# A change to a kernel

A Trainium2 kernel in Tile. Each change is traced through the code before it is run; then its result is given, and at the end why.

## The inputs

From the reference program:

~~~python
D_MODEL = 1024
BATCH = 1
SEQ = 2048
DEPTH = 1
D_SSM = D_MODEL // 2
SSM_GROUP = 16
N_SSM_GROUPS = D_SSM // SSM_GROUP
SSM_STATE = 64
DT_MIN = 0.001
DT_MAX = 0.1
D_CONV = D_MODEL // 2
CONV_WIDTH = 31
N_BRANCH = 2
SPLITS = [D_SSM, D_SSM + D_CONV, D_SSM + 2 * D_CONV, D_SSM + 2 * D_CONV + D_MODEL]
D_IN = D_SSM + 2 * D_CONV + N_BRANCH * D_MODEL
N_GROUPS = 4
N_EXP_PER_GROUP = 8
N_EXPERTS = N_GROUPS * N_EXP_PER_GROUP
TOP_K_INNER = 2
D_FF_EXPERT = D_MODEL // 4
ROW_BLOCK = 128
LN_EPS = 1e-5
ALPHA = (2.0 * DEPTH) ** 0.25
BETA = (8.0 * DEPTH) ** -0.25
kernel_name = "hybrid_s5_conformer_hmoe_deepnorm"
~~~

The reference program's inputs, by name, type and shape:

~~~text
x: float32 [1, 2048, 1024]
w_in: float32 [1, 1024, 3584]
b_in: float32 [1, 3584]
lam_re: float32 [1, 32, 64]
lam_im: float32 [1, 32, 64]
log_dt: float32 [1, 32]
ssm_b_re: float32 [1, 32, 64, 16]
ssm_b_im: float32 [1, 32, 64, 16]
ssm_c_re: float32 [1, 32, 16, 64]
ssm_c_im: float32 [1, 32, 16, 64]
ssm_d: float32 [1, 512]
w_glu: float32 [1, 512, 2048]
b_glu: float32 [1, 2048]
conv_w: float32 [1, 31, 1, 512]
conv_b: float32 [1, 512]
ln_c_g: float32 [1, 512]
ln_c_b: float32 [1, 512]
w_cout: float32 [1, 512, 1024]
b_cout: float32 [1, 1024]
w_out: float32 [1, 1024, 1024]
b_out: float32 [1, 1024]
ln1_g: float32 [1, 1024]
ln1_b: float32 [1, 1024]
w_route_group: float32 [1, 1024, 4]
b_route_group: float32 [1, 4]
w_route_expert: float32 [1, 1024, 32]
b_route_expert: float32 [1, 32]
w_gate: float32 [1, 32, 1024, 256]
w_up: float32 [1, 32, 1024, 256]
w_down: float32 [1, 32, 256, 1024]
ln2_g: float32 [1, 1024]
ln2_b: float32 [1, 1024]
~~~

## The kernel

This version passes the check below. Parts that the changes do not touch are left out, as marked.

~~~python
import math
from contextlib import ExitStack
import concourse.bass as bass
import concourse.tile as tile
from concourse import mybir
from concourse.bass import ds
from concourse._compat import with_exitstack
from concourse.masks import make_identity
F32 = mybir.dt.float32
F32R = mybir.dt.float32r
BF16 = mybir.dt.bfloat16
I32 = mybir.dt.int32
U32 = mybir.dt.uint32
AF = mybir.ActivationFunctionType
OP = mybir.AluOpType
AX = mybir.AxisListType
ET = mybir.EngineType
PSUM = bass.MemoryType.PSUM
DRAM = bass.MemoryType.DRAM
S = 2048
D = 1024
NS = 4
NT = 16
NE = 32
FF = 256
ALPHA = 2.0 ** 0.25
EPS = 1e-5
CAP = 2048
JB = 4
MAGIC = 12582912.0
RSQ = float(0x5F3759DF)
def dap(ap, offset, dims):
    return bass.AP(tensor=ap.tensor, offset=ap.offset + offset, ap=[list(d) for d in dims])
class K:
    pass
def _free(ap):
    n = 1
    for d in ap.shape[1:]:
        n *= d
    return n
class Clocked:
    def __init__(self, eng, cost):
        self.eng, self.cost, self.t = eng, cost, 0.0
    def __getattr__(self, name):
        f = getattr(self.eng, name)
        def call(*args, **kw):
            self.t += self.cost(name, args, kw)
            return f(*args, **kw)
        return call
def dve_cost(name, args, kw):
    n = _free(args[0])
    fast = name in ("tensor_scalar", "tensor_copy", "memset")
    ap = 0.06 if any(not isinstance(v, (int, float)) and _free(v) == 1 for v in args[2:4] if hasattr(v, "shape")) else 0.0
    return 0.16 + ap + n * (0.53e-3 if fast else 1.045e-3)
def pe_cost(name, args, kw):
    if name == "transpose":
        return 0.107
    n = max(_free(args[2]), 64)
    return n / 2400.0 * (4 if args[2].dtype == F32 else 1)
@with_exitstack
def layer(ctx, tc, a, out, dbg=None, upto="all"):
    nc = tc.nc
    A, G, SP = nc.scalar, nc.gpsimd, nc.sync
    V, PE = Clocked(nc.vector, dve_cost), Clocked(nc.tensor, pe_cost)
    dr = ctx.enter_context(tc.tile_pool(name="dr", bufs=1, space=DRAM))
    def dram(name, shape, dt=F32):
        if dbg is not None and name in dbg:
            return dbg[name]
        return dr.tile(shape, dt, name=name)
    cst = ctx.enter_context(tc.tile_pool(name="cst", bufs=1))
    big = ctx.enter_context(tc.tile_pool(name="big", bufs=1))
    wp = ctx.enter_context(tc.tile_pool(name="wp", bufs=1))
    ps = ctx.enter_context(tc.tile_pool(name="ps", bufs=1, space=PSUM))
    NBIG = 9
    def bigt(shape, dt, name):
        n = 1
        for d in shape[1:]:
            n *= d
        return big.tile(shape, dt, name=name, tag="big", bufs=NBIG)
    def pmm(shape, name="mm"):
        return ps.tile(shape, F32, name=name, tag="mm", bufs=4)
    def paux(shape, name="aux"):
        return ps.tile(shape, F32, name=name, tag="aux", bufs=4)
    ident = cst.tile([128, 128], F32, name="ident")
    make_identity(nc, ident[:])
    ones = cst.tile([128, 128], F32, name="ones")
    V.memset(ones, 1.0)
    onesm = cst.tile([128, 128], F32, name="onesm")
# ... lines 89 to 92 left out
    def fill(lead=-4.0):
        n = 0
        while bg and V.t < PE.t + lead:
            k = n % min(len(bg), 2 if bg[0].__name__ == 's5_constants' else 1)
            v = next(bg[k], "end")
            if v == "end":
                bg.pop(k)
            elif v == "wait":
                V.t = max(V.t, PE.t + lead)
            n += 1
    def drain():
        while bg:
            for _ in bg[0]:
                pass
            bg.pop(0)
    BI, BG, BC, CB, LG, LB = 0, 28, 44, 52, 56, 60
    cols = cst.tile([128, 64], F32, name="cols")
    cw = cst.tile([128, 124], F32, name="cw")
    def split(hi, lo, src, src2=None):
        A.activation(hi, src, AF.Copy)
        V.tensor_tensor(lo, src, hi.bitcast(F32), op=OP.subtract)
    def rsqrt(pool, dst, var, shape, tag):
        v = pool.tile(shape, F32, name="rs_v", tag=tag + "v")
        t = pool.tile(shape, F32, name="rs_t", tag=tag + "t")
        V.tensor_scalar(v, var, EPS, None, op0=OP.add)
        V.tensor_scalar(dst.bitcast(I32), v.bitcast(I32), -0.5, RSQ, op0=OP.mult, op1=OP.add)
        for _ in range(3):
            V.tensor_tensor(t, dst, dst, op=OP.mult)
            V.tensor_tensor(t, t, v, op=OP.mult)
            V.tensor_scalar(t, t, -0.5, 1.5, op0=OP.mult, op1=OP.add)
            V.tensor_tensor(dst, dst, t, op=OP.mult)
    class Wt:
        pass
    def wload(parts, nk):
        w = Wt()
        w.nk = nk
        w.raw = wp.tile([128, nk, 128], F32, name="wraw", tag="raw", bufs=1, padded_shape=[128, 8, 128])
        for src, k0 in parts:
            n = src.shape[0] // 128
            SP.dma_start(w.raw[:, k0:k0 + n, :], src.rearrange("(k p) c -> p k c", p=128))
        return w
    def wsplit(w):
        w.hi = wp.tile([128, w.nk, 128], F32R, name="whi", tag="hi", bufs=2, padded_shape=[128, 8, 128])
        w.lo = wp.tile([128, w.nk, 128], F32R, name="wlo", tag="lo", bufs=2, padded_shape=[128, 8, 128])
        split(w.hi, w.lo, w.raw)
    def mm3(p, wh, wl, xh, xl, first, last):
        PE.matmul(p, wh, xh, start=first, stop=False)
        PE.matmul(p, wh, xl, start=False, stop=False)
        PE.matmul(p, wl, xh, start=False, stop=last)
# ... lines 142 to 151 left out
    hd = dram("hd", [S, D])
    pctx = ExitStack()
    ev = pctx.enter_context(tc.tile_pool(name="ev", bufs=1, side="right"))
    p0 = ExitStack()
    P0 = p0.enter_context(tc.tile_pool(name="p0", bufs=1, side="right"))
    px = ExitStack()
    PX = px.enter_context(tc.tile_pool(name="px", bufs=1, side="right"))
    XH = [bigt([128, 8, 512], F32R, f"xh{s}") for s in range(NS)]
    XL = [bigt([128, 8, 512], F32R, f"xl{s}") for s in range(NS)]
    def win(m):
        return wload([(w_in[:, m * 128:(m + 1) * 128], 0)], 8)
    XT = {}
    def xfetch(i):
        XT[i] = PX.tile([128, D], F32, name="xt", bufs=3)
        SP.dma_start(XT[i], x[i * 128:(i + 1) * 128, :])
    def xturn(i, b):
        s, q = divmod(i, 4)
        xt = XT[i]
        pt = paux([128, 4, 128])
        for k in range(4):
            PE.transpose(pt[:, k, :], xt[:, (4 * b + k) * 128:(4 * b + k + 1) * 128], ident)
        hi = XH[s][:, 4 * b:4 * b + 4, q * 128:(q + 1) * 128]
        A.activation(hi, pt, AF.Copy)
        V.tensor_tensor(XL[s][:, 4 * b:4 * b + 4, q * 128:(q + 1) * 128], pt, hi.bitcast(F32), op=OP.subtract)
    def proj(w, s, between=None):
        p = pmm([128, 512])
        for k in range(8):
            if between is not None:
                between(k)
            mm3(p, w.hi[:, k, :], w.lo[:, k, :], XH[s][:, k, :], XL[s][:, k, :], k == 0, k == 7)
        return p
    xfetch(0)
    TILES = [8, 4, 9, 5, 10, 6, 11, 7, 0, 1, 2, 3] + list(range(12, 28))
    WQ = [win(TILES[0])]
    xfetch(1)
    xfetch(2)
    va = PX.tile([64, 128], F32, name="va")
    for r0, nm, n in ((BI, "b_in", 28), (BG, "b_glu", 16), (BC, "b_cout", 8), (CB, "conv_b", 4),
                      (LG, "ln_c_g", 4), (LB, "ln_c_b", 4)):
        SP.dma_start(va[r0:r0 + n, :], a[nm][0].rearrange("(r c) -> r c", c=128))
    vb = PX.tile([124, 128], F32, name="vb")
# ... lines 193 to 206 left out
    slot = [0]
    def later(k, f):
        late.append((slot[0] + k, f))
    def due():
        for e in [e for e in late if e[0] <= slot[0]]:
            late.remove(e)
            e[1]()
# ... lines 214 to 228 left out
    SG = {}
    def cb_evac(j):
        def f(s, p):
            SG[s] = ev.tile([128, 512], F32, name="sg", tag="ev", bufs=4)
            A.activation(SG[s], p, AF.Sigmoid, bias=cols[:, BI + 8 + j:BI + 9 + j])
        return f
    def ca_evac(j):
        def f(s, p):
            vt = SG.pop(s)
            V.scalar_tensor_tensor(vt, p, cols[:, BI + 4 + j:BI + 5 + j], vt, op0=OP.add, op1=OP.mult)
            G.dma_start(vd[j][:, 512 * s:512 * s + 512], vt)
        return f
    sp = pctx.enter_context(tc.tile_pool(name="sp", bufs=1))
    PWr = sp.tile([128, 16, 17], F32, name="PWr")
    PWi = sp.tile([128, 16, 17], F32, name="PWi")
    CTr = sp.tile([128, 16, 16], F32, name="CTr")
    CTi = sp.tile([128, 16, 16], F32, name="CTi")
    BB = sp.tile([128, 16, 2, 16], F32, name="BB")
    rho = sp.tile([128, 16], F32, name="rho")
    dsk = sp.tile([32, 16], F32, name="dsk")
    dmask = sp.tile([32, 16], F32, name="dmask")
    BD = [sp.tile([128, 2, 32], F32, name=f"BD{i}") for i in range(2)]
    def s5_constants():
        n = [0]
        def tmp(shape=None, dt=F32):
            n[0] += 1
            return P0.tile(shape or [128, 16], dt, name=f"t{n[0]}")
        lt = P0.tile([16, 2, 128], F32, name="lt")
        SP.dma_start(lt[:, 0, :], a["lam_re"][0].rearrange("(i t) p -> i (t p)", t=2))
        SP.dma_start(lt[:, 1, :], a["lam_im"][0].rearrange("(i t) p -> i (t p)", t=2))
        ld = P0.tile([16, 2], F32, name="ld")
        SP.dma_start(ld, a["log_dt"][0].rearrange("(i t) -> i t", t=2))
        lx = P0.tile([16, 2, 64], F32, name="lx")
# ... lines 262 to 266 left out
        l3 = P0.tile([128, 3, 16], F32, name="l3")
# ... lines 268 to 272 left out
        for ri, CT in ((0, CTr), (1, CTi)):
            nm = ("ssm_c_re", "ssm_c_im")[ri]
            for h in range(2):
                cl = P0.tile([128, 2, 64], F32, name="cl", bufs=2)
# ... lines 277 to 282 left out
        def vexp(dst, src):
            xc, kf, r, p, e = tmp(), tmp(), tmp(), tmp(), tmp(dt=I32)
            V.tensor_scalar(xc, src, -87.0, 88.0, op0=OP.max, op1=OP.min)
            V.tensor_scalar(kf, xc, 1.4426950408889634, MAGIC, op0=OP.mult, op1=OP.add)
            V.tensor_scalar(kf, kf, MAGIC, None, op0=OP.subtract)
            V.scalar_tensor_tensor(r, kf, -0.693359375, xc, op0=OP.mult, op1=OP.add)
            V.scalar_tensor_tensor(r, kf, 2.12194440e-4, r, op0=OP.mult, op1=OP.add)
            V.tensor_scalar(p, r, 1.0 / 5040.0, None, op0=OP.mult)
            for c in (1.0 / 720.0, 1.0 / 120.0, 1.0 / 24.0, 1.0 / 6.0, 0.5, 1.0):
                V.scalar_tensor_tensor(p, p, c, r, op0=OP.add, op1=OP.mult)
            V.tensor_scalar(e, kf, 127.0, 8388608.0, op0=OP.add, op1=OP.mult)
            V.scalar_tensor_tensor(dst, p, 1.0, e.bitcast(F32), op0=OP.add, op1=OP.mult)
# ... lines 295 to 298 left out
        V.tensor_tensor(t1, lr, dt, op=OP.mult)
        yield
        vexp(mag, t1)
        V.tensor_tensor(th, li, dt, op=OP.mult)
        yield
        kf, r, z, sn, cs = tmp(), tmp(), tmp(), tmp(), tmp()
        V.tensor_scalar(kf, th, 0.6366197723675814, MAGIC, op0=OP.mult, op1=OP.add)
        V.tensor_scalar(kf, kf, MAGIC, None, op0=OP.subtract)
# ... lines 307 to 309 left out
        V.tensor_tensor(z, r, r, op=OP.mult)
# ... lines 311 to 313 left out
        V.scalar_tensor_tensor(sn, sn, 1.0, r, op0=OP.add, op1=OP.mult)
# ... lines 315 to 318 left out
        V.tensor_scalar(cs, cs, 1.0, None, op0=OP.add)
        yield
        q, qa, qb = tmp(), tmp(), tmp()
        V.tensor_scalar(q, kf, 0.25, MAGIC, op0=OP.mult, op1=OP.add)
        V.tensor_scalar(q, q, MAGIC, None, op0=OP.subtract)
        V.scalar_tensor_tensor(q, q, -4.0, kf, op0=OP.mult, op1=OP.add)
        V.tensor_tensor(t1, q, q, op=OP.mult)
        V.tensor_scalar(t2, t1, 1.0, None, op0=OP.is_equal)
        V.tensor_tensor(qb, q, t2, op=OP.mult)
        V.tensor_scalar(qa, t1, -0.5, 1.0, op0=OP.mult, op1=OP.add)
        V.tensor_scalar(t2, t2, -1.0, 1.0, op0=OP.mult, op1=OP.add)
        V.tensor_tensor(qa, qa, t2, op=OP.mult)
        yield
        us, uc = tmp(), tmp()
        V.tensor_tensor(t1, qa, sn, op=OP.mult)
        V.tensor_tensor(t2, qb, cs, op=OP.mult)
        V.tensor_tensor(us, t1, t2, op=OP.add)
        V.tensor_tensor(t1, qa, cs, op=OP.mult)
        V.tensor_tensor(t2, qb, sn, op=OP.mult)
        V.tensor_tensor(uc, t1, t2, op=OP.subtract)
# ... lines 339 to 341 left out
        V.tensor_tensor(ar, mag, uc, op=OP.mult)
        V.tensor_tensor(ai, mag, us, op=OP.mult)
        yield
        am, fr, fi, den = tmp(), tmp(), tmp(), tmp()
        V.tensor_tensor(t1, lr, lr, op=OP.mult)
        V.tensor_tensor(den, li, li, op=OP.mult)
        V.tensor_tensor(den, den, t1, op=OP.add)
# ... lines 349 to 351 left out
        V.tensor_tensor(t1, am, lr, op=OP.mult)
        V.tensor_tensor(t2, ai, li, op=OP.mult)
        V.tensor_tensor(fr, t1, t2, op=OP.add)
        V.tensor_tensor(fr, fr, den, op=OP.mult)
        V.tensor_tensor(t1, ai, lr, op=OP.mult)
        V.tensor_tensor(t2, am, li, op=OP.mult)
        V.tensor_tensor(fi, t1, t2, op=OP.subtract)
        V.tensor_tensor(fi, fi, den, op=OP.mult)
        bl = P0.tile([128, 2, 16, 16], F32, name="bl")
        for ri, nm in ((0, "ssm_b_re"), (1, "ssm_b_im")):
# ... lines 362 to 364 left out
        def cmul(orr, oi, xr_, xi_, yr_, yi_, q1, q2):
            V.tensor_tensor(q1, xr_, yr_, op=OP.mult)
            V.tensor_tensor(q2, xi_, yi_, op=OP.mult)
            V.tensor_tensor(orr, q1, q2, op=OP.subtract)
            V.tensor_tensor(q1, xr_, yi_, op=OP.mult)
            V.tensor_tensor(q2, xi_, yr_, op=OP.mult)
            V.tensor_tensor(oi, q1, q2, op=OP.add)
        def bc(t, k):
            return t.unsqueeze(2).to_broadcast([128, 16, k])
# ... lines 374 to 381 left out
        V.tensor_tensor(rho, mag, mag, op=OP.mult)
        for _ in range(3):
# ... lines 384 to 391 left out
        zrow = PX.tile([32, 256], F32, name="zrow")
# ... lines 393 to 395 left out
        RT = p0.enter_context(tc.tile_pool(name="prt", bufs=1, side="right")).tile([128, 16, 2, 128], F32, name="RT")
# ... lines 397 to 431 left out
    CV = []
    bg.append(s5_constants())
    def xnext(s, k):
        i = 4 * (s + 1) + k // 2
        if i < NT:
            if k % 2 == 0 and i == 4:
                xfetch(4)
                xfetch(5)
            if k % 2 == 0 and i + 2 < NT:
                xfetch(i + 2)
            xturn(i, k % 2)
# ... lines 443 to 451 left out
    up = up_.enter_context(tc.tile_pool(name="up", bufs=1, side="right"))
    def u_evac(j):
        UT = up.tile([128, 16, 128], F32, name="ut", bufs=2)
        def f(s, p):
            o = UT[:, :, 32 * s:32 * s + 32].rearrange("p l c -> p c l")[:, :, ::-1]
            A.activation(o, p.rearrange("p (c l) -> p c l", l=16), AF.Identity, bias=cols[:, BI + j:BI + j + 1])
            if s == 3:
                for g in range(8):
                    A.dma_start(dap(ud[j], g * 32768, [[128, 16], [2048, 16], [1, 128]]), UT[16 * g:16 * g + 16])
        return f
# ... lines 462 to 464 left out
    ss = pctx.enter_context(tc.tile_pool(name="ss", bufs=1, side="right"))
    ST = {}
    def s5_a(i):
        st = ST[i] = K()
        CA = ss.tile([128, 2, 17, 16], F32, name="CA", bufs=2)
        st.CA = CA
        q1 = ss.tile([128, 17, 16], F32, name="q1")
        q2 = ss.tile([128, 17, 16], F32, name="q2")
# ... lines 473 to 476 left out
        V.tensor_tensor(q1, pr, cr, op=OP.mult)
        V.tensor_tensor(q2, pi, ci, op=OP.mult)
        V.tensor_tensor(CA[:, 0], q1, q2, op=OP.subtract)
        V.tensor_tensor(q1, pr, ci, op=OP.mult)
        V.tensor_tensor(q2, pi, cr, op=OP.mult)
        V.scalar_tensor_tensor(CA[:, 1], q1, -1.0, q2, op0=OP.mult, op1=OP.subtract)
        AB = ss.tile([128, 2, 16, 16], F32, name="AB")
# ... lines 484 to 488 left out
        V.tensor_tensor(u1, pr, br, op=OP.mult)
        V.tensor_tensor(u2, pi, bi, op=OP.mult)
        V.tensor_tensor(AB[:, 0], u1, u2, op=OP.subtract)
        V.tensor_tensor(u1, pr, bi, op=OP.mult)
        V.tensor_tensor(u2, pi, br, op=OP.mult)
# ... lines 494 to 499 left out
        ut = ss.tile([128, 2, 2, 128], F32, name="utl", bufs=1)
# ... lines 501 to 503 left out
        rc = ss.tile([128, 2, 128], F32, name="rc")
        SP.dma_start(rc.rearrange("p r c -> p (r c)"), rcd[i])
        st.rc = rc
    def s5_k(i):
        st = ST[i]
        pt = paux([128, 4, 128])
# ... lines 510 to 513 left out
        BT = ss.tile([128, 4, 128], F32, name="BT")
# ... lines 515 to 519 left out
        kt_ = ss.tile([32, 256], F32, name="kt")
        A.activation(kt_[:, 16:256], pk[:, 16:256], AF.Copy)
        def f():
            V.scalar_tensor_tensor(kt_[:, 0:16], dmask, dsk[:, i:i + 1], pk[:, 0:16], op0=OP.mult, op1=OP.add)
            G.dma_start(kd[i][:, 256:512], kt_)
            st.M0 = ss.tile([128, 2, 256], F32, name="M0", bufs=1)
            for par in range(2):
                SP.dma_start(st.M0[:, par, :], dap(kd[i], par * 16 * 512 + 144, [[16, 8], [512, 16], [1, 256]]))
        later(1, f)
    def s5_b(i):
# ... lines 530 to 537 left out
        def f():
            rcos = st.rc[:, 0:1, :].to_broadcast([128, 2, 128])
            rsin = st.rc[:, 1:2, :].to_broadcast([128, 2, 128])
            e1 = ss.tile([128, 2, 128], F32, name="e1")
            e2 = ss.tile([128, 2, 128], F32, name="e2")
            zz = ss.tile([128, 2, 128], F32, name="zz")
# ... lines 544 to 552 left out
            sx = ss.tile([128, 2, 129], F32, name="sx", bufs=2)
# ... lines 554 to 558 left out
    def s5_c(i):
        st = ST.pop(i)
        for par in range(2):
# ... lines 562 to 572 left out
            y1 = ss.tile([128, 2, 128], F32, name="y1", bufs=2)
            y2 = ss.tile([128, 2, 128], F32, name="y2", bufs=2)
            A.activation(y1, py, AF.Square)
            A.activation(y1, y1, AF.Identity, bias=onecol, scale=0.044715)
            def f(y1=y1, y2=y2, py=py):
                V.tensor_tensor(y2, y1, py, op=OP.mult)
                A.activation(y2, y2, AF.Sigmoid, scale=1.5957691216057308)
            def h(y1=y1, y2=y2, py=py, g=g):
                V.tensor_tensor(y1, y2, py, op=OP.mult)
                G.dma_start(dap(yd[g // 8], (g % 8) * 32768, [[128, 128], [16384, 2], [1, 128]]), y1)
            later(1, f)
            later(2, h)
    def g_evac(m):
        def f(s, p):
            gt = ev.tile([128, 512], F32, name="gt", tag="ev", bufs=4)
            A.activation(gt, p, AF.Sigmoid, bias=cols[:, BI + 12 + m:BI + 13 + m])
            A.dma_start(gd[m][s], gt)
        return f
    def s5_step():
        k = slot[0] - base
        i, q = divmod(k, 4)
        if q == 0:
            if 1 <= i <= 16:
                s5_c(i - 1)
            if i < 16:
                later(0, lambda: s5_a(i))
        elif i < 16:
            (None, s5_k, s5_b, lambda i: None)[q](i)
# ... lines 601 to 605 left out
    for _ in range(3):
# ... lines 607 to 613 left out
    def wglu(m):
        return wload([(w_glu[:, m * 128:(m + 1) * 128], 0), (w_glu[:, D + m * 128:D + (m + 1) * 128], 4)], 8)
    def wcout(m):
        return wload([(w_cout[:, m * 128:(m + 1) * 128], 0)], 4)
    wq = [wglu(0)]
    YF = []
# ... lines 620 to 627 left out
    YT = []
    def ysplit(s):
        YT.append(bigt([128, 2, 4, 512], F32R, f"yt{s}"))
        for j in range(4):
            src = YF[j // 2][:, j % 2, :, 32 * s:32 * s + 32].rearrange("p l c -> p c l")
            hi = YT[s][:, 0, j, :].rearrange("p (c l) -> p c l", l=16)
            A.activation(hi, src, AF.Copy)
            V.tensor_tensor(YT[s][:, 1, j, :].rearrange("p (c l) -> p c l", l=16), src, hi.bitcast(F32),
                            op=OP.subtract)
    gx = ExitStack()
    gp = gx.enter_context(tc.tile_pool(name="gp", bufs=1, side="right"))
    M = {}
    def gload(m, s):
        g = gp.tile([128, 512], F32, name="gl", bufs=4)
        SP.dma_start(g, gd[m][s])
        return g
    def conv_norm(s):
        cs = gp.tile([128, 4, 512], F32, name="cs", bufs=1)
        q = gp.tile([128, 2, 512], F32, name="cq", bufs=1)
# ... lines 647 to 655 left out
        PE.matmul(pm, onesm, t, start=True, stop=True)
# ... lines 657 to 673 left out
        rs = gp.tile([128, 4], F32, name="rs")
# ... lines 675 to 680 left out
        PE.matmul(pr, ones, dg, start=True, stop=True)
# ... lines 682 to 694 left out
    def norms():
        for s in range(NS):
            yield from conv_norm(s)
    bg.append(norms())
    ysplit(0)
    for m in range(8):
        w = wq[m]
        for s in range(NS):
# ... lines 703 to 716 left out
            sb = gp.tile([128, 512], F32, name="sb", bufs=2)
# ... lines 718 to 724 left out
    def csplit(s):
        ct = bigt([128, 2, 4, 512], F32R, f"ct{s}")
        cr = gp.tile([128, 4, 512], F32, name="cr", tag="cs", bufs=1)
        SP.dma_start(cr, cn[s])
        for j in range(2):
            split(ct[:, 0, 2 * j:2 * j + 2, :], ct[:, 1, 2 * j:2 * j + 2, :], cr[:, 2 * j:2 * j + 2, :])
        CT2.append(ct)
# ... lines 732 to 753 left out
    rc_ = ctx.enter_context(tc.tile_pool(name="rcp", bufs=1))
    dx = ExitStack()
    dp = dx.enter_context(tc.tile_pool(name="dp", bufs=1, side="right"))
    acc = dram("acc", [S, D])
    td = dram("td", [NE * CAP, 2], I32)
    WO = []
    for q in range(4):
        wo = bigt([128, 2, 2, D], F32R, f"wo{q}")
        for k in range(2):
            raw = wp.tile([128, D], F32, name="wor", tag="raw", bufs=1, padded_shape=[128, 1024])
# ... lines 764 to 766 left out
    bout = dp.tile([128, D], F32, name="bout")
    SP.dma_start(bout, dap(a["b_out"], 0, [[0, 128], [1, D]]))
    R = {}
    def xres(i):
        R[i] = dp.tile([128, D], F32, name="R", bufs=3)
        SP.dma_start(R[i], x[i * 128:(i + 1) * 128, :])
    xres(0)
    g1 = dp.tile([128, D], F32, name="g1")
    b1 = dp.tile([128, D], F32, name="b1")
    SP.dma_start(g1, dap(a["ln1_g"], 0, [[0, 128], [1, D]]))
    SP.dma_start(b1, dap(a["ln1_b"], 0, [[0, 128], [1, D]]))
    wr = rc_.tile([128, 8, 40], F32, name="wr")
    G.memset(wr, 0.0)
    SP.dma_start(wr[:, :, 0:4], a["w_route_group"][0].rearrange("(k p) c -> p k c", p=128))
    SP.dma_start(wr[:, :, 8:40], a["w_route_expert"][0].rearrange("(k p) c -> p k c", p=128))
    br_ = rc_.tile([128, 40], F32, name="br_")
    G.memset(br_, -1e30)
    SP.dma_start(br_[:, 0:4], dap(a["b_route_group"], 0, [[0, 128], [1, 4]]))
    SP.dma_start(br_[:, 8:40], dap(a["b_route_expert"], 0, [[0, 128], [1, 32]]))
    fl = dp.tile([128, 128], I32, name="fl")
    G.memset(fl, 1 << 20)
    for q in range(8):
        SP.dma_start(td[q * 8192:(q + 1) * 8192, :].rearrange("(p r) c -> p (r c)", p=128), fl)
    tokid = rc_.tile([128, NT], I32, name="tokid")
    G.iota(tokid, pattern=[[128, NT]], base=0, channel_multiplier=1)
    io32 = rc_.tile([128, 32], F32, name="io32")
    G.iota(io32, pattern=[[1, 32]], base=0, channel_multiplier=0, allow_small_or_imprecise_dtypes=True)
    tri = rc_.tile([128, 128], BF16, name="tri")
    onb = rc_.tile([128, 128], BF16, name="onb")
    G.memset(onb, 1.0)
    G.affine_select(tri, onb, pattern=[[1, 128]], compare_op=OP.is_gt, fill=0.0, base=0, channel_multiplier=-1)
    ohs = rc_.tile([128, 32], BF16, name="ohs")
    G.memset(ohs, 0.0)
    cnt = rc_.tile([1, 33], I32, name="cnt")
    MH = {}
    def msplit(i):
        s, q = divmod(i, 4)
        mh = wp.tile([128, 8, 128], F32R, name="mh", tag="hi", bufs=2)
        ml = wp.tile([128, 8, 128], F32R, name="ml", tag="lo", bufs=2)
        split(mh, ml, M[s][:, :, 128 * q:128 * q + 128])
        MH[i] = (mh, ml)
    def outproj(i, h):
        mh, ml = MH[i]
        p = pmm([128, 512])
        for k in range(8):
            c = slice(512 * h, 512 * h + 512)
            wo = WO[k // 2]
            PE.matmul(p, mh[:, k, :], wo[:, 0, k % 2, c], start=k == 0, stop=False)
            PE.matmul(p, mh[:, k, :], wo[:, 1, k % 2, c], start=False, stop=False)
            PE.matmul(p, ml[:, k, :], wo[:, 0, k % 2, c], start=False, stop=k == 7)
        return p
    def norm(pool, R, g, b):
        st = pool.tile([128, 2, 6], F32, name="n_st", bufs=2)
        for h in range(2):
            V.bn_stats(st[:, h, :], R[:, 512 * h:512 * h + 512])
        mv = pool.tile([128, 2], F32, name="n_mv", bufs=2)
        V.bn_aggr(mv, st)
        rs = pool.tile([128, 1], F32, name="n_rs", bufs=2)
        rsqrt(pool, rs, mv[:, 1:2], [128, 1], "n_")
        nm = pool.tile([128, 1], F32, name="n_nm", bufs=2)
        V.scalar_tensor_tensor(nm, mv[:, 0:1], -1.0, rs, op0=OP.mult, op1=OP.mult)
        A.activation(R, R, AF.Identity, bias=nm, scale=rs)
        V.tensor_tensor(R, R, g, op=OP.mult)
        V.tensor_tensor(R, R, b, op=OP.add)
    def radd(i, h, p):
        V.tensor_tensor(R[i][:, 512 * h:512 * h + 512], R[i][:, 512 * h:512 * h + 512], p, op=OP.add)
    def hstore(i):
        SP.dma_start(hd[i * 128:(i + 1) * 128, :], R[i])
        ah = dp.tile([128, D], F32, name="ah", bufs=1)
        A.activation(ah, R[i], AF.Copy, scale=ALPHA)
        A.dma_start(acc[i * 128:(i + 1) * 128, :], ah)
    HT = {}
    def hturn(i):
        hT = HT[i] = dp.tile([128, 8, 128], F32, name="hT", bufs=1)
        for b in range(2):
            pt = paux([128, 4, 128])
            for k in range(4):
                PE.transpose(pt[:, k, :], R[i][:, (4 * b + k) * 128:(4 * b + k + 1) * 128], ident)
            A.activation(hT[:, 4 * b:4 * b + 4, :], pt, AF.Copy)
    PZ = {}
    def logits(i):
        hT = HT.pop(i)
        pz = PZ[i] = paux([128, 40])
        for k in range(8):
            PE.matmul(pz, hT[:, k, :], wr[:, k, :], start=k == 0, stop=k == 7)
    RT_ = {}
    def rtile(n, name, dt=F32):
        return dp.tile([128, n] if isinstance(n, int) else [128] + n, dt, name=name, bufs=2)
    def route1(i):
# ... lines 856 to 858 left out
        V.tensor_tensor(z, pz, br_, op=OP.add)
        m8, i8 = t(8, "r_m8"), t(8, "r_i8", U32)
        V.max(m8, z[:, 0:8])
        V.max_index(i8, m8, z[:, 0:8])
        gi, nm = t(1, "r_gi"), t(1, "r_nm")
        V.tensor_scalar(nm, m8[:, 0:1], -1.0, None, op0=OP.mult)
        V.tensor_copy(gi, i8[:, 0:1])
        sp_, sm_ = t(4, "r_sp"), t(4, "r_sm")
        A.activation(sp_, z[:, 0:4], AF.Sigmoid, bias=nm, scale=1.0)
        A.activation(sm_, z[:, 0:4], AF.Sigmoid, bias=m8[:, 0:1], scale=-1.0)
        oh4 = t(4, "r_oh4")
        V.tensor_scalar(oh4, io32[:, 0:4], gi, None, op0=OP.is_equal)
# ... lines 871 to 877 left out
        dv, gt = t(1, "r_dv"), t(2, "r_gt")
        V.tensor_tensor(dv, e8[:, 0:1], e8[:, 1:2], op=OP.subtract)
        A.activation(gt[:, 0:1], dv, AF.Sigmoid)
        A.activation(gt[:, 1:2], dv, AF.Sigmoid, scale=-1.0)
        ef = t(2, "r_ef")
        V.tensor_copy(ef, j8[:, 0:2])
        V.scalar_tensor_tensor(ef, gi.to_broadcast([128, 2]), 8.0, ef, op0=OP.mult, op1=OP.add)
# ... lines 885 to 890 left out
        V.tensor_tensor(sp_, sp_, sm_, op=OP.mult)
        pg = t(1, "r_pg")
        V.tensor_reduce(pg, sp_, axis=AX.X, op=OP.add)
        V.reciprocal(pg, pg)
        sd = t([2, 2], "r_sd", I32)
        V.tensor_scalar(sd[:, :, 1].bitcast(F32), gt, pg, None, op0=OP.mult)
        V.tensor_copy(sd[:, :, 0], tokid[:, i:i + 1].to_broadcast([128, 2]))
        RT_[i] = (ef, oh, ob, sd)
    def rank(i):
        ef, oh, ob, sd = RT_[i]
        pk = paux([128, 32])
        PE.matmul(pk, tri, ob, start=True, stop=False)
        PE.matmul(pk, onb, ohs, start=False, stop=True)
        PZ[i] = pk
    def route2(i):
        ef, oh, ob, sd = RT_.pop(i)
        pk = PZ.pop(i)
        V.tensor_tensor(ohs, ohs, ob, op=OP.add)
        V.tensor_tensor(oh, oh, pk.unsqueeze(1).to_broadcast([128, 2, 32]), op=OP.mult)
        rk = rtile(2, "r_rk")
        V.tensor_reduce(rk, oh, axis=AX.X, op=OP.add)
        sl = rtile(2, "r_sl", I32)
        V.scalar_tensor_tensor(sl, ef, float(CAP), rk, op0=OP.mult, op1=OP.add)
        for k in range(2):
            G.indirect_dma_start(out=td, out_offset=bass.IndirectOffsetOnAxis(ap=sl[:, k:k + 1], axis=0),
                                 in_=sd[:, k, :], in_offset=None)
    def xscale(i):
        V.scalar_tensor_tensor(R[i], R[i], ALPHA, bout, op0=OP.mult, op1=OP.add)
    msplit(0)
    xscale(0)
    P_ = {}
    for i in range(NT + 2):
        if i + 1 < NT:
            xres(i + 1)
        if i < NT:
            P_[i, 0] = outproj(i, 0)
        if 2 <= i + 1 and 0 <= i - 2:
            rank(i - 2)
        if 1 <= i <= NT:
# ... lines 930 to 940 left out
        if 1 <= i <= NT:
            hturn(i - 1)
            logits(i - 1)
            route1(i - 1)
    pc = paux([128, 32])
    PE.matmul(pc, onb, ohs, start=True, stop=True)
    V.tensor_copy(cnt[:, 0:32], pc[0:1, :])
    V.tensor_reduce(cnt[:, 32:33], pc[0:1, :], axis=AX.X, op=OP.max)
    dx.close()
    if upto == "R":
        return
    wg, wu, wd = a["w_gate"][0], a["w_up"][0], a["w_down"][0]
    ex = ExitStack()
    ep = ex.enter_context(tc.tile_pool(name="ep", bufs=1, side="right"))
    XB = []
    for i in range(2):
        xb = ep.tile([128, D], F32, name=f"xb{i}")
        G.memset(xb, 0.0)
        XB.append(xb)
    class Ex:
        def __init__(self, e):
            self.e = e
            self.n = 0
        def rows(self, w):
            e = self.e
            return (w[e] if isinstance(e, int) else w[ds(e, 1)][0]).rearrange("(k p) f -> p k f", p=128)
        def load_gu(self):
            self.raw = bigt([128, 8, 512], F32, "eraw")
            SP.dma_start(self.raw[:, :, 0:256], self.rows(wg))
            SP.dma_start(self.raw[:, :, 256:512], self.rows(wu))
        def load_dn(self):
            self.rd = ep.tile([128, 2, D], F32, name="erd", bufs=1)
            SP.dma_start(self.rd, self.rows(wd))
        def step(self, n=1):
            for _ in range(n):
                k = self.n
                if k >= 6:
                    return
                self.n += 1
                if k == 0:
                    self.gu = [bigt([128, 2, 4, 512], F32R, "egu") for _ in range(2)]
                    self.dn = bigt([128, 2, 2, D], F32R, "edn")
                if k < 4:
                    t, r = self.gu[k // 2], k % 2
                    split(t[:, 0, 2 * r:2 * r + 2, :], t[:, 1, 2 * r:2 * r + 2, :], self.raw[:, 2 * k:2 * k + 2, :])
                else:
                    split(self.dn[:, 0, k - 4, :], self.dn[:, 1, k - 4, :], self.rd[:, k - 4, :])
    nblk = [0]
    class Blk:
        pass
    ENG = [ET.PE, ET.Activation, ET.DVE, ET.Pool]
    ALL = ENG + [ET.SP]
    def blocks_of(e):
        c = nc.values_load(cnt[0:1, e:e + 1], engines=ENG, min_val=0, max_val=S)
        ix = ep.tile([128, JB, 2], I32, name="ix", bufs=3)
        SP.dma_start(ix, dap(td, e * CAP * 2, [[2, 128], [256, JB], [1, 2]]))
        bl = []
        for b in range(JB):
            o = Blk()
            o.e, o.b, o.ix = e, b, ix
            o.cond = ExitStack if b == 0 else (lambda b=b: tc.If(c > 128 * b))
            bl.append(o)
        return bl
    def gather(o):
        o.xb = XB[nblk[0] % 2]
        nblk[0] += 1
        with o.cond():
            G.indirect_dma_start(out=o.xb, out_offset=None, in_=hd,
                                 in_offset=bass.IndirectOffsetOnAxis(ap=o.ix[:, o.b, 0:1], axis=0),
                                 bounds_check=S - 1, oob_is_err=False)
    def turn(o):
        o.hi = wp.tile([128, 8, 128], F32R, name="bh", tag="hi", bufs=2)
        o.lo = wp.tile([128, 8, 128], F32R, name="bl_", tag="lo", bufs=2)
        pts = [paux([128, 4, 128]) for _ in range(2)]
        with o.cond():
            for b in range(2):
                for k in range(4):
                    PE.transpose(pts[b][:, k, :], o.xb[:, (4 * b + k) * 128:(4 * b + k + 1) * 128], ident)
        with o.cond():
            for b in range(2):
                A.activation(o.hi[:, 4 * b:4 * b + 4, :], pts[b], AF.Copy)
        with o.cond():
            for b in range(2):
                V.tensor_tensor(o.lo[:, 4 * b:4 * b + 4, :], pts[b], o.hi[:, 4 * b:4 * b + 4, :].bitcast(F32),
                                op=OP.subtract)
    def gateup(o, gu):
        p = o.p = pmm([128, 512])
        with o.cond():
            for k in range(8):
                t = gu[k // 4]
                PE.matmul(p, o.hi[:, k, :], t[:, 0, k % 4, :], start=k == 0, stop=False)
                PE.matmul(p, o.hi[:, k, :], t[:, 1, k % 4, :], start=False, stop=False)
                PE.matmul(p, o.lo[:, k, :], t[:, 0, k % 4, :], start=False, stop=k == 7)
    def act(o):
        hid = o.h = ep.tile([128, FF], F32, name="hid", bufs=2)
        with o.cond():
            A.activation(hid, o.p[:, 0:FF], AF.Silu)
        with o.cond():
            V.tensor_tensor(hid, hid, o.p[:, FF:2 * FF], op=OP.mult)
    def turnh(o):
        pt = paux([128, 2, 128])
        with o.cond():
            for k in range(2):
                PE.transpose(pt[:, k, :], o.h[:, 128 * k:128 * k + 128], ident)
        o.hh = ep.tile([128, 2, 128], F32R, name="hh", bufs=2)
        o.hl = ep.tile([128, 2, 128], F32R, name="hl", bufs=2)
        with o.cond():
            A.activation(o.hh, pt, AF.Copy)
        with o.cond():
            V.tensor_tensor(o.hl, pt, o.hh.bitcast(F32), op=OP.subtract)
    def down(o, dn):
        p = [pmm([128, 512]) for _ in range(2)]
        with o.cond():
            for h in range(2):
                c = slice(512 * h, 512 * h + 512)
                for k in range(2):
                    PE.matmul(p[h], o.hh[:, k, :], dn[:, 0, k, c], start=k == 0, stop=False)
                    PE.matmul(p[h], o.hh[:, k, :], dn[:, 1, k, c], start=False, stop=False)
                    PE.matmul(p[h], o.hl[:, k, :], dn[:, 0, k, c], start=False, stop=k == 1)
        y = ep.tile([128, D], F32, name="yy", bufs=2)
        wt = o.ix[:, o.b, 1:2].bitcast(F32)
        with o.cond():
            for h in range(2):
                A.activation(y[:, 512 * h:512 * h + 512], p[h], AF.Copy, scale=wt)
        with o.cond():
            G.indirect_dma_start(out=acc, out_offset=bass.IndirectOffsetOnAxis(ap=o.ix[:, o.b, 0:1], axis=0),
                                 in_=y, in_offset=None, bounds_check=S - 1, oob_is_err=False, compute_op=OP.add)
    W = [Ex(e) for e in range(NE)]
    W[0].load_gu()
    W[0].load_dn()
    W[0].step(6)
    W[1].load_gu()
    W[1].load_dn()
    blocks = blocks_of(0)
    gather(blocks[0])
    gather(blocks[1])
    turn(blocks[0])
    prev = None
    n = 0
    while n < len(blocks):
        o = blocks[n]
        nx = W[o.e + 1] if o.e + 1 < NE else None
        if o.b == 0:
            if nx is not None:
                blocks += blocks_of(o.e + 1)
            if o.e + 2 < NE:
                W[o.e + 2].load_gu()
        gateup(o, W[o.e].gu)
        if nx is not None and o.b == 0:
            nx.step(4)
        act(o)
        if n + 1 < len(blocks):
            turn(blocks[n + 1])
        if nx is not None and o.b == 0:
            nx.step(2)
            if o.e + 2 < NE:
                W[o.e + 2].load_dn()
        if prev is not None:
            down(prev, W[prev.e].dn)
        if n + 2 < len(blocks):
            gather(blocks[n + 2])
        turnh(o)
        prev = o
        n += 1
    down(prev, W[prev.e].dn)
    mx = nc.values_load(cnt[0:1, NE:NE + 1], engines=ALL, min_val=0, max_val=S)
    with tc.If(mx > 128 * JB):
        with tc.For_i(0, NE, 1) as e:
            c = nc.values_load(cnt[0:1, ds(e, 1)], engines=ALL, min_val=0, max_val=S)
            with tc.If(c > 128 * JB):
                w = Ex(e)
                w.load_gu()
                w.load_dn()
                w.step(6)
                with tc.For_i(JB, S // 128, 1) as b:
                    with tc.If(c > b * 128):
                        o = Blk()
                        o.cond = ExitStack
                        o.b = 0
                        o.ix = ep.tile([128, 1, 2], I32, name="ixo", bufs=1)
                        SP.dma_start(o.ix[:, 0, :], td[ds(e * CAP + b * 128, 128), :])
                        gather(o)
                        turn(o)
                        gateup(o, w.gu)
                        act(o)
                        turnh(o)
                        down(o, w.dn)
    ex.close()
    fp = ctx.enter_context(tc.tile_pool(name="fp", bufs=1, side="right"))
    g2 = fp.tile([128, D], F32, name="g2")
    b2 = fp.tile([128, D], F32, name="b2")
    SP.dma_start(g2, dap(a["ln2_g"], 0, [[0, 128], [1, D]]))
    SP.dma_start(b2, dap(a["ln2_b"], 0, [[0, 128], [1, D]]))
    for i in range(NT):
        R = fp.tile([128, D], F32, name="F", bufs=4)
        SP.dma_start(R, acc[i * 128:(i + 1) * 128, :])
        norm(fp, R, g2, b2)
        G.dma_start(out[0, i * 128:(i + 1) * 128, :], R)
_INS = ["x", "w_in", "b_in", "lam_re", "lam_im", "log_dt", "ssm_b_re", "ssm_b_im", "ssm_c_re", "ssm_c_im",
# ... lines 1140 to 1142 left out
def kernel(**inputs):
    import numpy as np
    import concourse.bacc as bacc
    from concourse.bass_utils import run_bass_kernel_spmd
    nc = bacc.Bacc("TRN2", target_bir_lowering=False, num_devices=1)
    arrays, args = {}, {}
    for name in _INS:
        v = np.ascontiguousarray(inputs[name])
        arrays[f"in_{name}_dram"] = v
        args[name] = nc.dram_tensor(f"in_{name}_dram", v.shape, mybir.dt.from_np(v.dtype), kind="ExternalInput").ap()
    out = nc.dram_tensor("out_0_dram", (1, S, D), F32, kind="ExternalOutput").ap()
    with tile.TileContext(nc) as tc:
        layer(tc, args, out)
    r = run_bass_kernel_spmd(nc, [arrays], core_ids=[0])
    return r.results[0]["out_0_dram"]
~~~

## The check

Each version is built for the chip and then run in the instruction-level simulator with its race detector on. The run must end, and the outputs must be finite and agree with the reference within bounds. A version can fail by a data race, a semaphore race, a deadlock, NaN or inf, wrong values, a read of memory that it has not written, or a refusal by the build. The simulator fills memory that was never written with NaN and refuses most reads of bytes that still belong to an earlier tile. Tile gives a tile its slot at its first write; tiles of one tag take their slots in the order in which the code first writes them, while other ready work may be reordered; a deadlock over slots is found when the kernel is built.

## Change 1, to the kernel above

~~~diff
--- before.py
+++ after.py
@@ -952,11 +952,18 @@
     wg, wu, wd = a["w_gate"][0], a["w_up"][0], a["w_down"][0]
     ex = ExitStack()
     ep = ex.enter_context(tc.tile_pool(name="ep", bufs=1, side="right"))
-    XB = []
-    for i in range(2):
-        xb = ep.tile([128, D], F32, name=f"xb{i}")
-        G.memset(xb, 0.0)
-        XB.append(xb)
+    XA = [ep.tile([128, D], F32, name=f"xa{i}") for i in range(3)]
+    XE = [ep.tile([128, D], F32, name=f"xe{i}") for i in range(2)]
+    for t in XA + XE:
+        G.memset(t, 0.0)
+    def pairs(n, name, shape, dt=F32):
+        return [ep.tile(shape, dt, name=f"{name}{i}") for i in range(n)]
+    BH, BL = [[wp.tile([128, 8, 128], F32R, name=f"{nm}{i}", tag=tag, bufs=2) for i in range(2)]
+              for nm, tag in (("bh", "hi"), ("bl", "lo"))]
+    HH = pairs(2, "hh", [128, 2, 128], F32R)
+    HL = pairs(2, "hl", [128, 2, 128], F32R)
+    HID = pairs(2, "hid", [128, FF])
+    IXC = pairs(2, "ixc", [128, 2], I32)
     class Ex:
         def __init__(self, e):
             self.e = e
@@ -964,12 +971,11 @@
         def rows(self, w):
             e = self.e
             return (w[e] if isinstance(e, int) else w[ds(e, 1)][0]).rearrange("(k p) f -> p k f", p=128)
-        def load_gu(self):
+        def load(self):
             self.raw = bigt([128, 8, 512], F32, "eraw")
             SP.dma_start(self.raw[:, :, 0:256], self.rows(wg))
             SP.dma_start(self.raw[:, :, 256:512], self.rows(wu))
-        def load_dn(self):
-            self.rd = ep.tile([128, 2, D], F32, name="erd", bufs=1)
+            self.rd = RD[:, self.e % 2 if isinstance(self.e, int) else 0]
             SP.dma_start(self.rd, self.rows(wd))
         def step(self, n=1):
             for _ in range(n):
@@ -979,152 +985,136 @@
                 self.n += 1
                 if k == 0:
                     self.gu = [bigt([128, 2, 4, 512], F32R, "egu") for _ in range(2)]
+                if k == 4:
                     self.dn = bigt([128, 2, 2, D], F32R, "edn")
                 if k < 4:
                     t, r = self.gu[k // 2], k % 2
                     split(t[:, 0, 2 * r:2 * r + 2, :], t[:, 1, 2 * r:2 * r + 2, :], self.raw[:, 2 * k:2 * k + 2, :])
                 else:
                     split(self.dn[:, 0, k - 4, :], self.dn[:, 1, k - 4, :], self.rd[:, k - 4, :])
-    nblk = [0]
-    class Blk:
-        pass
     ENG = [ET.PE, ET.Activation, ET.DVE, ET.Pool]
     ALL = ENG + [ET.SP]
-    def blocks_of(e):
-        c = nc.values_load(cnt[0:1, e:e + 1], engines=ENG, min_val=0, max_val=S)
-        ix = ep.tile([128, JB, 2], I32, name="ix", bufs=3)
-        SP.dma_start(ix, dap(td, e * CAP * 2, [[2, 128], [256, JB], [1, 2]]))
-        bl = []
-        for b in range(JB):
-            o = Blk()
-            o.e, o.b, o.ix = e, b, ix
-            o.cond = ExitStack if b == 0 else (lambda b=b: tc.If(c > 128 * b))
-            bl.append(o)
-        return bl
-    def gather(o):
-        o.xb = XB[nblk[0] % 2]
-        nblk[0] += 1
-        with o.cond():
-            G.indirect_dma_start(out=o.xb, out_offset=None, in_=hd,
-                                 in_offset=bass.IndirectOffsetOnAxis(ap=o.ix[:, o.b, 0:1], axis=0),
-                                 bounds_check=S - 1, oob_is_err=False)
-    def turn(o):
-        o.hi = wp.tile([128, 8, 128], F32R, name="bh", tag="hi", bufs=2)
-        o.lo = wp.tile([128, 8, 128], F32R, name="bl_", tag="lo", bufs=2)
-        pts = [paux([128, 4, 128]) for _ in range(2)]
-        with o.cond():
-            for b in range(2):
-                for k in range(4):
-                    PE.transpose(pts[b][:, k, :], o.xb[:, (4 * b + k) * 128:(4 * b + k + 1) * 128], ident)
-        with o.cond():
-            for b in range(2):
-                A.activation(o.hi[:, 4 * b:4 * b + 4, :], pts[b], AF.Copy)
-        with o.cond():
-            for b in range(2):
-                V.tensor_tensor(o.lo[:, 4 * b:4 * b + 4, :], pts[b], o.hi[:, 4 * b:4 * b + 4, :].bitcast(F32),
-                                op=OP.subtract)
-    def gateup(o, gu):
-        p = o.p = pmm([128, 512])
-        with o.cond():
-            for k in range(8):
-                t = gu[k // 4]
-                PE.matmul(p, o.hi[:, k, :], t[:, 0, k % 4, :], start=k == 0, stop=False)
-                PE.matmul(p, o.hi[:, k, :], t[:, 1, k % 4, :], start=False, stop=False)
-                PE.matmul(p, o.lo[:, k, :], t[:, 0, k % 4, :], start=False, stop=k == 7)
-    def act(o):
-        hid = o.h = ep.tile([128, FF], F32, name="hid", bufs=2)
-        with o.cond():
-            A.activation(hid, o.p[:, 0:FF], AF.Silu)
-        with o.cond():
-            V.tensor_tensor(hid, hid, o.p[:, FF:2 * FF], op=OP.mult)
-    def turnh(o):
+    CNT, IX = {}, {}
+    def table(e):
+        CNT[e] = nc.values_load(cnt[0:1, e:e + 1], engines=ENG, min_val=0, max_val=S)
+        IX[e] = ep.tile([128, JB, 2], I32, name="ix", bufs=4)
+        SP.dma_start(IX[e], dap(td, e * CAP * 2, [[2, 128], [256, JB], [1, 2]]))
+    def gather(xb, idx):
+        G.indirect_dma_start(out=xb, out_offset=None, in_=hd,
+                             in_offset=bass.IndirectOffsetOnAxis(ap=idx, axis=0),
+                             bounds_check=S - 1, oob_is_err=False)
+    def turn(xb, hi, lo):
+        for b in range(2):
+            pt = paux([128, 4, 128])
+            for k in range(4):
+                PE.transpose(pt[:, k, :], xb[:, (4 * b + k) * 128:(4 * b + k + 1) * 128], ident)
+            A.activation(hi[:, 4 * b:4 * b + 4, :], pt, AF.Copy)
+            V.tensor_tensor(lo[:, 4 * b:4 * b + 4, :], pt, hi[:, 4 * b:4 * b + 4, :].bitcast(F32), op=OP.subtract)
+    def gateup(hi, lo, gu):
+        p = pmm([128, 512])
+        for k in range(8):
+            t = gu[k // 4]
+            PE.matmul(p, hi[:, k, :], t[:, 0, k % 4, :], start=k == 0, stop=False)
+            PE.matmul(p, hi[:, k, :], t[:, 1, k % 4, :], start=False, stop=False)
+            PE.matmul(p, lo[:, k, :], t[:, 0, k % 4, :], start=False, stop=k == 7)
+        return p
+    def act(p, hid):
+        A.activation(hid, p[:, 0:FF], AF.Silu)
+        V.tensor_tensor(hid, hid, p[:, FF:2 * FF], op=OP.mult)
+    def turnh(hid, hh, hl):
         pt = paux([128, 2, 128])
-        with o.cond():
+        for k in range(2):
+            PE.transpose(pt[:, k, :], hid[:, 128 * k:128 * k + 128], ident)
+        A.activation(hh, pt, AF.Copy)
+        V.tensor_tensor(hl, pt, hh.bitcast(F32), op=OP.subtract)
+    def down(hh, hl, dn, ixc):
+        y = ep.tile([128, D], F32, name="yy", bufs=2)
+        for h in range(2):
+            p = pmm([128, 512])
+            c = slice(512 * h, 512 * h + 512)
             for k in range(2):
-                PE.transpose(pt[:, k, :], o.h[:, 128 * k:128 * k + 128], ident)
-        o.hh = ep.tile([128, 2, 128], F32R, name="hh", bufs=2)
-        o.hl = ep.tile([128, 2, 128], F32R, name="hl", bufs=2)
-        with o.cond():
-            A.activation(o.hh, pt, AF.Copy)
-        with o.cond():
-            V.tensor_tensor(o.hl, pt, o.hh.bitcast(F32), op=OP.subtract)
-    def down(o, dn):
-        p = [pmm([128, 512]) for _ in range(2)]
-        with o.cond():
-            for h in range(2):
-                c = slice(512 * h, 512 * h + 512)
-                for k in range(2):
-                    PE.matmul(p[h], o.hh[:, k, :], dn[:, 0, k, c], start=k == 0, stop=False)
-                    PE.matmul(p[h], o.hh[:, k, :], dn[:, 1, k, c], start=False, stop=False)
-                    PE.matmul(p[h], o.hl[:, k, :], dn[:, 0, k, c], start=False, stop=k == 1)
-        y = ep.tile([128, D], F32, name="yy", bufs=2)
-        wt = o.ix[:, o.b, 1:2].bitcast(F32)
-        with o.cond():
-            for h in range(2):
-                A.activation(y[:, 512 * h:512 * h + 512], p[h], AF.Copy, scale=wt)
-        with o.cond():
-            G.indirect_dma_start(out=acc, out_offset=bass.IndirectOffsetOnAxis(ap=o.ix[:, o.b, 0:1], axis=0),
-                                 in_=y, in_offset=None, bounds_check=S - 1, oob_is_err=False, compute_op=OP.add)
+                PE.matmul(p, hh[:, k, :], dn[:, 0, k, c], start=k == 0, stop=False)
+                PE.matmul(p, hh[:, k, :], dn[:, 1, k, c], start=False, stop=False)
+                PE.matmul(p, hl[:, k, :], dn[:, 0, k, c], start=False, stop=k == 1)
+            A.activation(y[:, c], p, AF.Copy, scale=ixc[:, 1:2].bitcast(F32))
+        G.indirect_dma_start(out=acc, out_offset=bass.IndirectOffsetOnAxis(ap=ixc[:, 0:1], axis=0),
+                             in_=y, in_offset=None, bounds_check=S - 1, oob_is_err=False, compute_op=OP.add)
+    RD = bigt([128, 2, 2, D], F32, "erd")
     W = [Ex(e) for e in range(NE)]
-    W[0].load_gu()
-    W[0].load_dn()
+    def pend(e):
+        return HH[e % 2], HL[e % 2], W[e].dn, IXC[e % 2]
+    def unit(e, b):
+        hi, lo = BH[(e + b) % 2], BL[(e + b) % 2]
+        p = gateup(hi, lo, W[e].gu)
+        if b == 0 and e + 1 < NE:
+            W[e + 1].step(4)
+        if b and b + 1 < JB:
+            with tc.If(CNT[e] > 128 * (b + 1)):
+                gather(XA[e % 3] if b % 2 else XE[e % 2], IX[e][:, b + 1, 0:1])
+        hid = HID[(e + b) % 2]
+        act(p, hid)
+        def rest(nxt):
+            if nxt is not None:
+                turn(*nxt)
+            if b == 0:
+                if e:
+                    down(*pend(e - 1))
+            else:
+                down(HH[e % 2], HL[e % 2], W[e].dn, IXC[e % 2])
+            V.tensor_copy(IXC[e % 2], IX[e][:, b, :])
+            turnh(hid, HH[e % 2], HL[e % 2])
+        def over():
+            rest((XA[(e + 1) % 3], BH[(e + 1) % 2], BL[(e + 1) % 2]) if e + 1 < NE else None)
+        if b + 1 == JB:
+            over()
+        else:
+            with tc.If(CNT[e] > 128 * (b + 1)) as c:
+                x = XE[e % 2] if b % 2 == 0 else XA[e % 3]
+                rest((x, BH[(e + b + 1) % 2], BL[(e + b + 1) % 2]))
+                unit(e, b + 1)
+            with c.Else():
+                over()
+    def extra(e):
+        with tc.If(CNT[e] > 128):
+            gather(XE[e % 2], IX[e][:, 1, 0:1])
+    W[0].load()
+    W[1].load()
     W[0].step(6)
-    W[1].load_gu()
-    W[1].load_dn()
-    blocks = blocks_of(0)
-    gather(blocks[0])
-    gather(blocks[1])
-    turn(blocks[0])
-    prev = None
-    n = 0
-    while n < len(blocks):
-        o = blocks[n]
-        nx = W[o.e + 1] if o.e + 1 < NE else None
-        if o.b == 0:
-            if nx is not None:
-                blocks += blocks_of(o.e + 1)
-            if o.e + 2 < NE:
-                W[o.e + 2].load_gu()
-        gateup(o, W[o.e].gu)
-        if nx is not None and o.b == 0:
-            nx.step(4)
-        act(o)
-        if n + 1 < len(blocks):
-            turn(blocks[n + 1])
-        if nx is not None and o.b == 0:
-            nx.step(2)
-            if o.e + 2 < NE:
-                W[o.e + 2].load_dn()
-        if prev is not None:
-            down(prev, W[prev.e].dn)
-        if n + 2 < len(blocks):
-            gather(blocks[n + 2])
-        turnh(o)
-        prev = o
-        n += 1
-    down(prev, W[prev.e].dn)
+    for e in range(3):
+        table(e)
+    gather(XA[0], IX[0][:, 0, 0:1])
+    gather(XA[1], IX[1][:, 0, 0:1])
+    extra(0)
+    turn(XA[0], BH[0], BL[0])
+    for e in range(NE):
+        if e + 2 < NE:
+            W[e + 2].load()
+            gather(XA[(e + 2) % 3], IX[e + 2][:, 0, 0:1])
+        if e + 3 < NE:
+            table(e + 3)
+        if e + 1 < NE:
+            extra(e + 1)
+        unit(e, 0)
+        if e + 1 < NE:
+            W[e + 1].step(2)
+    down(*pend(NE - 1))
     mx = nc.values_load(cnt[0:1, NE:NE + 1], engines=ALL, min_val=0, max_val=S)
     with tc.If(mx > 128 * JB):
         with tc.For_i(0, NE, 1) as e:
             c = nc.values_load(cnt[0:1, ds(e, 1)], engines=ALL, min_val=0, max_val=S)
             with tc.If(c > 128 * JB):
                 w = Ex(e)
-                w.load_gu()
-                w.load_dn()
+                w.load()
                 w.step(6)
                 with tc.For_i(JB, S // 128, 1) as b:
                     with tc.If(c > b * 128):
-                        o = Blk()
-                        o.cond = ExitStack
-                        o.b = 0
-                        o.ix = ep.tile([128, 1, 2], I32, name="ixo", bufs=1)
-                        SP.dma_start(o.ix[:, 0, :], td[ds(e * CAP + b * 128, 128), :])
-                        gather(o)
-                        turn(o)
-                        gateup(o, w.gu)
-                        act(o)
-                        turnh(o)
-                        down(o, w.dn)
+                        ix = ep.tile([128, 2], I32, name="ixo", bufs=1)
+                        SP.dma_start(ix, td[ds(e * CAP + b * 128, 128), :])
+                        gather(XA[0], ix[:, 0:1])
+                        turn(XA[0], BH[0], BL[0])
+                        act(gateup(BH[0], BL[0], w.gu), HID[0])
+                        turnh(HID[0], HH[0], HL[0])
+                        down(HH[0], HL[0], w.dn, ix)
     ex.close()
     fp = ctx.enter_context(tc.tile_pool(name="fp", bufs=1, side="right"))
     g2 = fp.tile([128, D], F32, name="g2")
~~~

### Trace

1. The hunks, in order.
   - Hunk 1: `XB` (2 tiles) becomes `XA` (3) and `XE` (2), all memset. Fixed tiles are added: `BH`/`BL` (tags `hi`/`lo`, bufs 2), `HH`, `HL`, `HID`, `IXC`.
   - Hunk 2: `load_gu` and `load_dn` merge into `load`. `rd` becomes a half of `RD`, which takes one slot of tag `big`.
   - Hunk 3: `edn` is made at `k == 4`. `Blk` and the block list go. `table`, a recursive `unit` with `If`/`Else`, `extra` and a new driver loop arrive. `ix` goes from bufs 3 to 4. The down weight is read from `IXC`. The overflow loop uses the fixed tiles.

2. Names and space. `RD` is bound after the class but before `W[0].load()`. `RD[:, e % 2]` is [128, 2, D], which matches `rows(wd)`. `ep` now holds 20480 (XA, XE) + 2048 (HID) + 2048 (HH) + 2048 (HL) + 8192 (yy) + 128 (ix) + 64 (IXC) + 32 (ixo) = 35040 bytes, about 4 KiB more than before. With big 148608, wp 20480, printed cst 2288 and rcp about 2340, the sum is about 208800. The Trainium skill gives about 208 KiB usable, so about 4 KiB stays free. As a cross-check, the closed pool `dp` stood on the same base with at least 33280 bytes (R 12288, bout, g1 and b1 12288, fl 512, ah 4096, hT 4096), plus the small route and norm tiles. Unseen cst lines could take some of this, but nothing printed overflows.

3. Do the `big` slots (9) suffice? First writes run raw0, RD, raw1, gu0 twice, dn0.
   - Trip e=0: live are RD, raw1, gu0 ×2, dn0 = 5. raw2 makes 6, gu1 ×2 makes 8, and dn1 at the end takes a ninth at most, since raw1 is free after `step(4)`.
   - Middle trip e: RD, raw(e+1), gu(e) ×2, dn(e), dn(e-1) = 6. raw(e+2) makes 7 and gu(e+1) ×2 makes 9. dn(e+1) comes after `unit(e, 0)`, when dn(e-1) has had its `down(*pend(e - 1))` and raw(e+1) its split.
   - Had `edn` stayed at `k == 0`, the count would have been 10 with dn(e-1) still waiting; `if k == 4:` is what prevents that.
   - Last trip e=31 loads nothing. The overflow loop needs RD + raw + 2 gu + dn = 5.

   No slot cycle appears.

4. `RD` halves. `W[e + 2].load()` in trip e overwrites half e%2. The reader of W[e].rd is `W[e + 1].step(2)` of trip e-1 (for e=0, `W[0].step(6)`), earlier in the code. The write-after-read dependency is on one tile, so Tile puts in the wait.

5. `IX` and `CNT`. Tables 0 to 2 precede the loop, and trip e adds e+3. Live then are e, e+1, e+2 and e+3, four of bufs 4. The last read of IX[e-1] is `V.tensor_copy(IXC[e % 2], IX[e][:, b, :])` in trip e-1. Down no longer reads `ix`, so the pending block does not hold a fifth slot.

6. Does the weight survive `tensor_copy` on int32? Column 1 carries float bits. The Trainium skill says VectorE computes in fp32 and integer operands are exact only below 2^24. If the copy went through fp32, bits of a weight near 0.5 are about 2^30, where spacing is 64, so at worst the weight would shift by 32 ulp, about 4e-6 relative. Token ids and the fill value 1<<20 stay exact. Such a shift would be near the rounding of the surrounding arithmetic and would not make wrong values by itself. The destination is the same dtype, and both operands are in SBUF.

7. The gather buffers. Block 0 of e goes to XA[e%3], block 1 to XE[e%2] by `extra(e)`, block 2 to XA[e%3] by the gather in `unit(e, 1)`, and block 3 to XE[e%2] by the one in `unit(e, 2)`. The turn picks `XE[e % 2] if b % 2 == 0 else XA[e % 3]`: b=0 gives XE (block 1), b=1 XA (block 2), b=2 XE (block 3). These match. Trip e gathers e+2 into XA[(e+2)%3] = XA[(e-1)%3], whose last reader, block 0 or 2 of e-1, is earlier. XA[(e+1)%3] is untouched until `over()`. Out-of-range rows keep zeros or older finite rows, because every tile was memset.

8. Turned operands and parity. `unit(e, b)` reads BH[(e+b)%2], and the next block goes to BH[(e+b+1)%2]. On leaving early, `over()` writes BH[(e+1)%2]. From b=0 that is the other buffer. From b=1 it is the buffer that this unit's `gateup` read, but `gateup` stands first, so it is a tracked write-after-read. `unit(e + 1, 0)` reads BH[(e+1)%2] on all four exits.

9. The pending down. At b=0, `rest` runs `down(*pend(e - 1))`, then copies IXC[e%2] and fills HH[e%2]. At b=1 it runs down on HH[e%2] (block 0) first, then refills with block 1. Both exits leave exactly one pending block in HH[e%2]. Trip 0 skips the down through `if e:`, and `down(*pend(NE - 1))` ends the chain. Every executed block is scattered once, with its own indices.

10. Could the branches leave a tile unwritten? BH[1], HH[0], HL[0] and IXC[0] are first written in the `If` body and again by `over()` in `Else`, so either path writes them before the later read. HID[1] can first be written in `unit(0, 1)` only, but trip e=1 writes it outside any branch before reading. The earlier code also first-wrote `o.hi` and `y` inside an `If`. `c.Else()` follows its `If` directly. The bodies use PE, ACT, DVE and Pool, which are exactly `ENG`; no `SP.dma_start` falls inside `unit`.

11. PSUM. `p` of a unit is consumed by `act` before the branch, `down` takes one bank at a time, and `turn` one aux bank at a time; each tag has 4 slots. Groups start with `start=k == 0` in their own bank. TensorE writes and the ACT/DVE reads of one bank are ordered by Tile's same-bank tracking. In `turn`, ACT reads `pt` to write `hi`, and DVE reads `pt` together with `hi`, so the two readers are chained. In `down`, the ACT reads of each `p` follow its group.

12. Scatter-add into `acc`. The Trainium skill warns that two accumulating DMAs over the same bytes lose additions unless the second waits. All scatters write the tile `acc`, whose successive writes Tile orders, inside branches as well as outside. Within one DMA the tokens of an expert are distinct, and fill rows are dropped by `bounds_check`.

13. Overflow path: `isinstance(self.e, int)` sends a register e to half 0. XA[0], BH[0], HID[0] and HH[0] are all written before use in each trip, and `ixo` is [128, 2], which fits `ix[:, 0:1]` and `ixc[:, 1:2]`.

14. Weighing. No fault was found in the printed lines. The riskiest new access is the `BH`/`HH` reuse across `If` and `Else`, closed by the parity of step 8 and by `over()` writing the same tiles on each exit. What remains open is slot and wait bookkeeping over nested `If`/`Else` with tiles such as `yy` made in both branches, and the space margin of about 4 KiB. The forecast is that the version passes.

Verdict before the run: it passes the check (chance of passing: 70 in 100).

### Result

The version passed the check.

## Why change 1 passed

A near version deadlocked:

~~~text
DeadlockException: Deadlock detected!
Tile hid_10943 (needed by I-10873, BassTileConditionalBlock from kernel.py::1069) is waiting for a slot of tag 'hid' (without tag= or offset=, a tile's tag is its name) of pool 'ep' (bufs=2); all of that tag's slots are held by hid_10817, hid_10870.
If the tiles on a line above must be live at the same time, raise bufs= for their tag or give some of them another tag.
  line 1142, in kernel: with tile.TileContext(nc) as tc:
~~~

From that version to this one:

~~~diff
--- before.py
+++ after.py
@@ -963,4 +963,5 @@
     HH = pairs(2, "hh", [128, 2, 128], F32R)
     HL = pairs(2, "hl", [128, 2, 128], F32R)
+    HID = pairs(2, "hid", [128, FF])
     IXC = pairs(2, "ixc", [128, 2], I32)
     class Ex:
@@ -975,5 +976,5 @@
             SP.dma_start(self.raw[:, :, 0:256], self.rows(wg))
             SP.dma_start(self.raw[:, :, 256:512], self.rows(wu))
-            self.rd = bigt([128, 2, D], F32, "erd")
+            self.rd = RD[:, self.e % 2 if isinstance(self.e, int) else 0]
             SP.dma_start(self.rd, self.rows(wd))
         def step(self, n=1):
@@ -985,4 +986,5 @@
                 if k == 0:
                     self.gu = [bigt([128, 2, 4, 512], F32R, "egu") for _ in range(2)]
+                if k == 4:
                     self.dn = bigt([128, 2, 2, D], F32R, "edn")
                 if k < 4:
@@ -1017,9 +1019,7 @@
             PE.matmul(p, lo[:, k, :], t[:, 0, k % 4, :], start=False, stop=k == 7)
         return p
-    def act(p):
-        hid = ep.tile([128, FF], F32, name="hid", bufs=2)
+    def act(p, hid):
         A.activation(hid, p[:, 0:FF], AF.Silu)
         V.tensor_tensor(hid, hid, p[:, FF:2 * FF], op=OP.mult)
-        return hid
     def turnh(hid, hh, hl):
         pt = paux([128, 2, 128])
@@ -1040,4 +1040,5 @@
         G.indirect_dma_start(out=acc, out_offset=bass.IndirectOffsetOnAxis(ap=ixc[:, 0:1], axis=0),
                              in_=y, in_offset=None, bounds_check=S - 1, oob_is_err=False, compute_op=OP.add)
+    RD = bigt([128, 2, 2, D], F32, "erd")
     W = [Ex(e) for e in range(NE)]
     def pend(e):
@@ -1051,5 +1052,6 @@
             with tc.If(CNT[e] > 128 * (b + 1)):
                 gather(XA[e % 3] if b % 2 else XE[e % 2], IX[e][:, b + 1, 0:1])
-        hid = act(p)
+        hid = HID[(e + b) % 2]
+        act(p, hid)
         def rest(nxt):
             if nxt is not None:
@@ -1111,6 +1113,6 @@
                         gather(XA[0], ix[:, 0:1])
                         turn(XA[0], BH[0], BL[0])
-                        hid = act(gateup(BH[0], BL[0], w.gu))
-                        turnh(hid, HH[0], HL[0])
+                        act(gateup(BH[0], BL[0], w.gu), HID[0])
+                        turnh(HID[0], HH[0], HL[0])
                         down(HH[0], HL[0], w.dn, ix)
     ex.close()
~~~

The place most easily broken is the lifetime of the SiLU tile across the nested branches. In `unit`, `act(p, hid)` runs before `with tc.If(CNT[e] > 128 * (b + 1)) as c:`, while `turnh(hid, HH[e % 2], HL[e % 2])` reads it inside the body through `rest`, or inside `Else` through `over()`. The body also holds `unit(e, b + 1)`, which needs its own `hid`.

In the near version `act` made a fresh `hid` with `bufs=2` on every call. The units of one expert nest up to four deep (b = 0 to 3). Every outer tile still has a reader in the matching `Else`, after the whole body, so its release depends on an accessor not yet scheduled. With two held, the third unit's tile cannot get a slot. The message shows this: `hid_10943`, needed by a `BassTileConditionalBlock`, waits while `hid_10817` and `hid_10870` hold both slots.

Here `hid = HID[(e + b) % 2]` takes one of two tiles made once. Reuse is then an ordinary ordered overwrite: each of the two has a tag of its own, so no unit waits for a slot that another unit's `hid` holds. Unit b+2 overwrites the tile only after `rest` of unit b has read it in that body; the `Else` runs only if the body does not.

The fixed `RD` lowers the demand on tag `big`. `if k == 4:` does not, since a tile gets its slot at its first write and `edn` is first written at `k == 4` in either form. The message tests neither.

On a chip. No chip run of this version is shown, and a pass in the simulator leaves that open.

The trace in hindsight. The forecast was right, but the deciding point was missed. Step 10 looked at `HID` only for unwritten tiles; no step asked whether a `hid` read in an `Else` would hold its slot through the nested body. Step 14 left "slot and wait bookkeeping over nested `If`/`Else`" open; the pass settles the slots, `yy` included, and the space margin, and the waits on the paths that ran.

Step 3 is false in "Had `edn` stayed at `k == 0`, the count would have been 10" and in "`if k == 4:` is what prevents that": a slot is given at the first write, not at the `tile()` call, and the first write of `edn` is the `split` at `k == 4` wherever the call stands, so the count is 9 either way.

To carry over. When straight-line blocks become nested `If`/`Else` bodies in Tile, check each tile written before a branch and read in its `Else`: it holds its slot through the whole body, so count nesting depth against `bufs`, or use fixed tiles made once outside.
